# A change to a kernel

A Trainium2 kernel in Tile for eight cores. Each change is traced through the code before it is run; then its result is given, and at the end why.

## The inputs

From the reference program:

~~~python
D_MODEL = 2048
BATCH = 1
SEQ = 512
DEPTH = 1
HEAD_DIM = 128
CONV_WIDTH = D_MODEL // 2
CONV_GROUPS = CONV_WIDTH // HEAD_DIM
DIL_PAIRS = ((128, 1), (512, 4), (2048, 16))
N_DIL = len(DIL_PAIRS)
HEADS_PER_DIL = (D_MODEL // 2) // HEAD_DIM
N_PAT_HEADS = N_DIL * HEADS_PER_DIL
ATTN_OUT_WIDTH = HEADS_PER_DIL * HEAD_DIM
MIX_WIDTH = CONV_WIDTH + ATTN_OUT_WIDTH
QKV_WIDTH = N_PAT_HEADS * HEAD_DIM
PROJ_WIDTH = 3 * CONV_WIDTH + 3 * QKV_WIDTH
SPLITS = [CONV_WIDTH, 2 * CONV_WIDTH, 3 * CONV_WIDTH,
          3 * CONV_WIDTH + QKV_WIDTH, 3 * CONV_WIDTH + 2 * QKV_WIDTH]
D_FF = 256 * (-(-(8 * D_MODEL) // (3 * 256)))
N_BUCKETS = 32
MAX_DISTANCE = 2048
BLK = 128
LN_EPS = 1e-5
ALPHA = (2 * DEPTH) ** 0.25
BETA = (8 * DEPTH) ** -0.25
kernel_name = "hybrid_conv_dilated_attn_deepnorm_layer"
_drawn_inputs = setup_float32
def setup_float32(seed: int = 0) -> dict:
    key = jax.random.key(0)
    ks = jax.random.split(key, 13)
    f32 = jnp.float32
    col_scale = jnp.concatenate([
        jnp.full((CONV_WIDTH,), BETA, f32),
        jnp.ones((2 * CONV_WIDTH + 2 * QKV_WIDTH,), f32),
        jnp.full((QKV_WIDTH,), BETA, f32)])
    return {
        "x": jax.random.normal(ks[0], (BATCH, SEQ, D_MODEL), f32),
        "w_in": jax.random.normal(ks[1], (DEPTH, D_MODEL, PROJ_WIDTH), f32) * (D_MODEL ** -0.5) * col_scale,
        "conv_mix_w": jax.random.normal(ks[2], (DEPTH, 3, CONV_WIDTH), f32) * (3 ** -0.5),
        "w_out": jax.random.normal(ks[3], (DEPTH, MIX_WIDTH, D_MODEL), f32) * (MIX_WIDTH ** -0.5) * BETA,
        "ln1_g": 1.0 + 0.02 * jax.random.normal(ks[4], (DEPTH, D_MODEL), f32),
        "ln1_b": 0.02 * jax.random.normal(ks[5], (DEPTH, D_MODEL), f32),
        "w_up": jax.random.normal(ks[6], (DEPTH, D_MODEL, 2 * D_FF), f32) * (D_MODEL ** -0.5) * BETA,
        "ffn_conv_w": jax.random.normal(ks[7], (DEPTH, 3, 2 * D_FF), f32) * (3 ** -0.5),
        "ffn_conv_b": 0.02 * jax.random.normal(ks[8], (DEPTH, 2 * D_FF), f32),
        "w_down": jax.random.normal(ks[9], (DEPTH, D_FF, D_MODEL), f32) * (D_FF ** -0.5) * BETA,
        "ln2_g": 1.0 + 0.02 * jax.random.normal(ks[10], (DEPTH, D_MODEL), f32),
        "ln2_b": 0.02 * jax.random.normal(ks[11], (DEPTH, D_MODEL), f32),
        "rel_bias": 0.2 * jax.random.normal(ks[12], (N_BUCKETS, N_PAT_HEADS), f32),
    }
def setup_float32(seed=0):
    import zlib
    import numpy as np
    out = dict(_drawn_inputs(seed))
    spreads = {}
    factors = {'ln1_g': 7.775,
     'ln1_b': 7.433,
     'ffn_conv_b': 8.0,
     'ln2_g': 8.202,
     'ln2_b': 8.328,
     'rel_bias': 8.0}
    for name, (base, spread) in spreads.items():
        noise = np.random.default_rng([zlib.crc32(name.encode()), seed]).standard_normal(out[name].shape)
        drawn = base * np.exp(spread * noise) if base else spread * noise
        out[name] = __import__('jax').numpy.asarray(drawn.astype(out[name].dtype))
    for name, factor in factors.items():
        out[name] = (out[name] * factor).astype(out[name].dtype)
    return out
def setup_inputs():
    return {k: jnp.asarray(v).astype(jnp.bfloat16) for k, v in setup_float32(0).items()}
~~~

## The kernel

This version passes the check below.

~~~python
import math
import ml_dtypes
import numpy as np
import concourse.bass as bass
from concourse import mybir
ALL = [list(range(8))]
BF = mybir.dt.bfloat16
F32 = mybir.dt.float32
ALU = mybir.AluOpType
ACT = mybir.ActivationFunctionType
AX = mybir.AxisListType
D = 2048
S = 512
HALF = 256
HD = 128
DILS = (1, 4, 16)
DFF = 5632
FC = DFF // 8
KT = D // 128
ALPHA = 2.0 ** 0.25
SCALE = HD ** -0.5
EPS = 1e-5
NEG = -1e30
def input_shard_spec():
    return {}
def _bucket(dist):
    n = np.maximum(dist, 1).astype(np.float32)
    large = 16 + (np.log(n / 16) / math.log(2048 / 16) * 16).astype(np.int32)
    large = np.minimum(large, 31)
    return np.where(dist < 16, dist, large).astype(np.int32)
def _onehot():
    m = np.zeros((33, 3, 640), np.float32)
    dist = 511 - np.arange(640)
    for g, dil in enumerate(DILS):
        ok = (dist >= 0) & (dist % dil == 0) & (dist // dil <= 128)
        b = _bucket(np.clip(dist, 0, None))
        for j in range(640):
            m[b[j] if ok[j] else 32, g, j] = 1.0
    return m.astype(ml_dtypes.bfloat16)
def kernel(tc, ins, outs):
    nc = tc.nc
    out = outs[0]
    x, w_in, w_up = ins["x"], ins["w_in"], ins["w_up"]
    pid = nc.sync.partition_id()
    gpid = nc.gpsimd.partition_id()
    ET = mybir.EngineType
    SYNC = mybir.DependencyInfo(mybir.DependencyClass.Sync, mybir.DependencyReason.DATA)
    def after(later, earlier):
        tc.add_manual_dep(later.ins, earlier.ins.name, SYNC, reason="paces the weight loads")
    bf16 = ml_dtypes.bfloat16
    onehot_d = nc.inline_tensor(_onehot(), name="onehot_c")
    ident_d = nc.inline_tensor(np.eye(128).astype(bf16), name="ident_c")
    flip_d = nc.inline_tensor(np.eye(128)[::-1].copy().astype(bf16), name="flip_c")
    p = np.arange(128)
    blk = ((p[:, None] // 8) == (p[None, :] // 8)).astype(np.float32) / D
    blk_d = nc.inline_tensor(blk, name="blk_c")
    sel = np.zeros((32, 4, 128), np.float32)
    for i in range(4):
        for c in range(8):
            sel[8 * i + c, i, c::8] = 1.0
    sel_d = nc.inline_tensor(sel.astype(bf16), name="sel_c")
    scr = nc.dram_tensor("bias_scr", [3, 640], BF)
    O_WIN, O_XT, O_WUP, O_HT, O_R1, O_WOUT = 0, 49152, 65536, 110592, 126976, 143360
    O_STRIP = O_WOUT + 8192
    O_QK = O_STRIP + 3072
    O_V = O_QK + 6144
    O_CV = O_V + 3072
    O_Y = O_CV + 5152
    O_S = O_Y + 2048
    O_PART = O_S + 5120 + 2 * 2560 + 2560
    O_MISC = O_PART + 2 * 4096
    O_FF = O_QK + 1024
    O_UB = O_WOUT
    MAIN = O_MISC
    with (
        tc.sbuf_pool(name="main", bufs=1) as mp,
        tc.sbuf_pool(name="small", bufs=1) as sp,
        tc.psum_pool(name="ps", bufs=1) as pp,
        tc.manual_schedule(engines={ET.PE, ET.DVE, ET.Activation, ET.Pool, ET.SP}),
    ):
        def T(shape, dt, off, name):
            return mp.tile(shape, dt, name=name, offset=off)
        def psum(tag, shape=(128, 512), dt=F32):
            n = {"mm": 3, "s": 2, "pt": 1, "y": 1, "misc": 1}[tag]
            return pp.tile(list(shape), dt, tag=tag, bufs=n, name="ps_" + tag)
        loads = []
        def paced(dma, gate=None):
            if len(loads) >= 2:
                after(dma, loads[-2])
            if gate is not None:
                after(dma, gate)
            loads.append(dma)
        def wload(tile, base):
            return nc.sync.dma_start(
                tile,
                w_in[0, :, bass.ds(pid * 128 + base, 128)].rearrange("(k p) c -> p k c", p=128),
            )
        xs = [T([128, D], BF, O_WUP + 4096 * t, f"xs{t}") for t in range(4)]
        wq = [T([128, KT, 128], BF, O_WIN + 4096 * i, f"wq{i}") for i in range(6)]
        wv = T([128, 3, KT, 128], BF, O_WIN + 4096 * 6, "wv")
        wc = [T([128, KT, 128], BF, O_WIN + 4096 * (9 + i), f"wc{i}") for i in range(3)]
        ident = sp.tile([128, 128], BF, name="ident")
        nc.scalar.dma_start(ident[:], ident_d[:, :])
        tbl = sp.tile([33, 3], BF, name="tbl")
        nc.vector.memset(tbl[32:33, :], NEG)
        with nc.allow_non_contiguous_dma(reason="32 table entries"):
            for g in range(3):
                nc.gpsimd.dma_start(tbl[0:32, g:g + 1], ins["rel_bias"][:, bass.ds(gpid + g * 8, 1)])
        def xload(t):
            return nc.sync.dma_start(xs[t][:], x[0, t * 128:(t + 1) * 128, :])
        xload(0)
        xload(1)
        xload(2)
        dq0 = wload(wq[0][:], 3072)
        loads.append(xload(3))
        oh = T([33, 3, 640], BF, O_PART, "oh")
        nc.scalar.dma_start(oh[:], onehot_d[:, :, :])
        flip = sp.tile([128, 128], BF, name="flip")
        nc.scalar.dma_start(flip[:], flip_d[:, :])
        dq1 = wload(wq[1][:], 6144)
        after(dq1, dq0)
        loads.append(dq1)
        for g in (1, 2):
            paced(wload(wq[2 * g][:], 3072 + g * 1024))
            paced(wload(wq[2 * g + 1][:], 6144 + g * 1024))
        for g in range(3):
            paced(wload(wv[:, g], 9216 + g * 1024))
        for i in range(3):
            paced(wload(wc[i][:], 1024 * (0, 2, 1)[i]))
        blk_s = sp.tile([128, 128], F32, name="blk")
        sel_s = sp.tile([32, 4, 128], BF, name="sel")
        gbr = T([32, 256], BF, O_PART + 7680, "gbr")
        cwm = sp.tile([3, 128], BF, name="cwm")
        cwr = sp.tile([44, 128], BF, name="cwr")
        def col(tap, i):
            return 40 + tap if i == 5 else (5 * tap + i if i < 5 else 20 + 5 * tap + i - 6)
        def param_loads():
            nc.gpsimd.dma_start(blk_s[:], blk_d[:, :])
            nc.gpsimd.dma_start(sel_s[:], sel_d[:, :, :])
            for i, n in enumerate(("ln1_g", "ln1_b", "ln2_g", "ln2_b")):
                nc.gpsimd.dma_start(gbr[8 * i:8 * i + 8, :], ins[n][0, :].rearrange("(c f) -> c f", c=8))
            nc.gpsimd.dma_start(cwm[:], ins["conv_mix_w"][0, :, bass.ds(gpid * 128, 128)])
            fw, fb = ins["ffn_conv_w"], ins["ffn_conv_b"]
            for part in range(2):
                base = part * DFF
                for t in range(3):
                    nc.gpsimd.dma_start(
                        cwr[20 * part + 5 * t:20 * part + 5 * t + 5, :],
                        fw[0, t, bass.ds(gpid * FC + base, 640)].rearrange("(i c) -> i c", c=128),
                    )
                nc.gpsimd.dma_start(
                    cwr[20 * part + 15:20 * part + 20, :],
                    fb[0, bass.ds(gpid * FC + base, 640)].rearrange("(i c) -> i c", c=128),
                )
                nc.gpsimd.dma_start(
                    cwr[40:43, 64 * part:64 * part + 64], fw[0, :, bass.ds(gpid * FC + base + 640, 64)]
                )
                nc.gpsimd.dma_start(
                    cwr[43:44, 64 * part:64 * part + 64], fb[0:1, bass.ds(gpid * FC + base + 640, 64)]
                )
        wout = T([128, 2, D], BF, O_WOUT, "wout")
        for i in range(2):
            paced(nc.sync.dma_start(wout[:, i, :], ins["w_out"][0, bass.ds(pid * 128 + 1024 * i, 128), :]))
        xres = [sp.tile([128, 256], BF, name=f"xres{t}") for t in range(4)]
        for t in range(4):
            paced(nc.sync.dma_start(
                xres[t][:], x[0, bass.ds(pid * 16 + t * 128, 16), :].rearrange("p (c f) -> (p c) f", c=8)
            ))
        xT = T([128, KT, S], BF, O_XT, "xT")
        qk = [T([128, S], BF, O_QK + 1024 * i, f"qk{i}") for i in range(6)]
        def xpose(t):
            for k0, n, tag, eng in (
                (0, 8, "s", nc.vector.tensor_copy),
                (8, 5, ("pt", "misc")[t % 2], nc.scalar.copy),
                (13, 3, "s", nc.vector.tensor_copy),
            ):
                pt = psum(tag, (128, n, 128), BF)
                for j in range(n):
                    k = k0 + j
                    nc.tensor.transpose(pt[:, j, :], xs[t][:, k * 128:(k + 1) * 128], ident[:])
                eng(xT[:, k0:k0 + n, t * 128:(t + 1) * 128], pt[:])
        def evict_qk(i, ps):
            if i % 2 == 0:
                nc.scalar.mul(qk[i][:], ps[:], SCALE)
            else:
                nc.vector.tensor_copy(qk[i][:], ps[:])
        def proj_qk(i):
            ps = psum("mm")
            for k in range(KT):
                nc.tensor.matmul(ps[:], wq[i][:, k, :], xT[:, k, :], start=k == 0, stop=k == KT - 1)
            evict_qk(i, ps)
        warm = T([128, 256], BF, O_S + 7168, "warm")
        nc.vector.memset(warm[:], 0.0)
        def keep_warm(n):
            ps = psum("y", (128, 256))
            for _ in range(n):
                nc.tensor.matmul(ps[:], warm[:, 0:128], warm[:], start=True, stop=True)
        keep_warm(14)
        xpose(0)
        xpose(1)
        ps0 = psum("mm")
        def proj_q0(t):
            sl = slice(t * 128, (t + 1) * 128)
            for k in range(KT):
                nc.tensor.matmul(ps0[:, sl], wq[0][:, k, :], xT[:, k, sl], start=k == 0, stop=k == KT - 1)
        xpose(2)
        keep_warm(8)
        proj_q0(0)
        proj_q0(1)
        proj_q0(2)
        xpose(3)
        proj_q0(3)
        evict_qk(0, ps0)
        bvec = T([1, 3, 640], BF, O_PART + 3840, "bvec")
        def bias_row(g, tags):
            for hh in range(2):
                ps = psum(tags[hh], (1, 320))
                nc.tensor.matmul(ps[:], tbl[:, g:g + 1], oh[:, g, hh * 320:(hh + 1) * 320], start=True, stop=True)
                eng = (nc.vector.tensor_copy, nc.scalar.copy)[hh]
                eng(bvec[:, g, hh * 320:(hh + 1) * 320], ps[:])
        bias_row(0, ("s", "s"))
        proj_qk(1)
        bias_row(1, ("s", "s"))
        bias_row(2, ("y", "misc"))
        nc.gpsimd.dma_start(scr[:, :].unsqueeze(0), bvec[:])
        strips = T([128, 3, 512], BF, O_STRIP, "strips")
        rows = T([128, 3, 512], BF, O_S, "rows")
        nc.gpsimd.dma_start(rows[:], bass.AP(scr, 0, [[1, 128], [640, 3], [1, 512]]))
        param_loads()
        mhalf = sp.tile([128, 2], F32, name="mhalf")
        nc.gpsimd.memset(mhalf[:], -0.5)
        proj_qk(2)
        proj_qk(3)
        proj_qk(4)
        proj_qk(5)
        for g in range(3):
            ps = psum(("s", "s", "misc")[g])
            nc.tensor.matmul(ps[:], flip[:], rows[:, g, :], start=True, stop=True)
            nc.vector.tensor_copy(strips[:, g, :], ps[:])
        GB = sp.tile([128, 4, 256], BF, name="GB")
        cw = sp.tile([128, 47], F32, name="cw")
        def params():
            for i in range(2):
                ps = psum("mm")
                for j in range(2):
                    nc.tensor.matmul(
                        ps[:, 256 * j:256 * j + 256], sel_s[:, 2 * i + j, :], gbr[:], start=True, stop=True
                    )
                nc.scalar.copy(GB[:, 2 * i:2 * i + 2, :].rearrange("p a b -> p (a b)"), ps[:])
            ps = psum("misc", (128, 48), BF)
            nc.tensor.transpose(ps[:, 0:44], cwr[:], ident[0:44, 0:44])
            nc.tensor.transpose(ps[:, 44:47], cwm[:], ident[0:3, 0:3])
            nc.vector.tensor_copy(cw[:], ps[:, 0:47])
        V = T([128, 4, 384], BF, O_V, "V")
        u_sb = T([128, S], BF, O_CV, "u_sb")
        tcv = T([128, S + 8], F32, O_CV + 1024, "tcv")
        ccv = T([128, S], F32, O_CV + 1024 + 2080, "ccv")
        yT = [T([128, S], BF, O_Y + 1024 * i, f"yT{i}") for i in range(2)]
        nc.vector.memset(tcv[:, 0:2], 0.0)
        def v_tile(t):
            ps = psum("mm")
            for k in range(KT):
                nc.tensor.matmul(
                    ps[:, 0:384], xT[:, k, t * 128:(t + 1) * 128], wv[:, :, k, :], start=k == 0, stop=k == KT - 1
                )
            nc.scalar.copy(V[:, t, :], ps[:, 0:384])
        def conv(i, h):
            lo, hi = h * HALF, (h + 1) * HALF
            ps = psum("mm")
            for k in range(KT):
                nc.tensor.matmul(ps[:, 0:HALF], wc[i][:, k, :], xT[:, k, lo:hi], start=k == 0, stop=k == KT - 1)
            if i == 0:
                nc.scalar.copy(u_sb[:, lo:hi], ps[:, 0:HALF])
            elif i == 1:
                nc.vector.tensor_tensor(tcv[:, 2 + lo:2 + hi], u_sb[:, lo:hi], ps[:, 0:HALF], ALU.mult)
                c_ = ccv[:, lo:hi]
                nc.scalar.activation(c_, tcv[:, lo:hi], ACT.Identity, scale=cw[:, 44:45])
                for tap in (1, 2):
                    nc.vector.scalar_tensor_tensor(
                        c_, tcv[:, lo + tap:hi + tap], cw[:, 44 + tap:45 + tap], c_, ALU.mult, ALU.add
                    )
            else:
                nc.vector.tensor_tensor(yT[0][:, lo:hi], ccv[:, lo:hi], ps[:, 0:HALF], ALU.mult)
        att = {}
        def scores(n):
            spans, off = [], 0
            for g in range(3):
                k0 = max(0, n - 1) if g == 0 else 0
                spans.append((g, k0, off))
                off += 128 * (n + 1 - k0)
            W = off
            s_sb = T([128, 1280], F32, O_WUP + 34816 + 5120 * (n % 2), f"s_sb{n}")
            for g, k0, o in spans:
                w = 128 * (n + 1 - k0)
                ps = psum(("s", "s", "y")[g])
                nc.tensor.matmul(
                    ps[:, 0:w], qk[2 * g][:, n * 128:(n + 1) * 128], qk[2 * g + 1][:, k0 * 128:(n + 1) * 128],
                    start=True, stop=True,
                )
                nc.vector.tensor_tensor(s_sb[:, o:o + w], ps[:, 0:w], strips[:, g, 512 - w:512], ALU.add)
            st = sp.tile([128, 4], F32, tag="attst", bufs=2, name="attst")
            nc.vector.reduce_max(st[:, 0:1], s_sb[:, 0:W], axis=AX.X, negate=True)
            P = T([128, W], BF, O_S + (0, 768, 2304, 4352)[n], f"P{n}")
            nc.scalar.activation(P[:], s_sb[:, 0:W], ACT.Exp, bias=st[:, 0:1], accum_out=st[:, 1:2])
            att[n] = (P, [(g, k0 + j, o + 128 * j) for g, k0, o in spans for j in range(n + 1 - k0)], st)
        def scaleP(n):
            P, blocks, st = att[n]
            nc.vector.reciprocal(st[:, 2:3], st[:, 1:2])
            nc.vector.tensor_scalar(P[:], P[:], st[:, 2:3], None, ALU.mult)
        def probsT(n):
            P, blocks, _ = att[n]
            PT = T([128, 1280], BF, O_S + 6912 + 2560 * (n % 2), f"PT{n}")
            half = (len(blocks) + 1) // 2
            for b0, nb, tag in ((0, half, "pt"), (half, len(blocks) - half, "misc")):
                pt = psum(tag, (128, 1024), BF)
                for j in range(nb):
                    o = blocks[b0 + j][2]
                    nc.tensor.transpose(pt[:, j * 128:(j + 1) * 128], P[:, o:o + 128], ident[:])
                eng = nc.vector.tensor_copy if b0 == 0 else nc.scalar.copy
                eng(PT[:, b0 * 128:(b0 + nb) * 128], pt[:, 0:nb * 128])
            att[n] = (PT, blocks)
        def values(n):
            PT, blocks = att[n]
            py = psum("y", (128, 128))
            for i, (g, kb, o) in enumerate(blocks):
                nc.tensor.matmul(
                    py[:], V[:, kb, g * 128:(g + 1) * 128], PT[:, i * 128:(i + 1) * 128],
                    start=i == 0, stop=i == len(blocks) - 1,
                )
            nc.scalar.copy(yT[1][:, n * 128:(n + 1) * 128], py[:])
        npart = [0]
        def send_tile(cc, sem, recv, lhs, rhs, ks, t, late=False, fine=False, hook=None):
            part = T([128, 8, 256], BF, O_PART + 4096 * (npart[0] % 2), f"part{npart[0]}")
            npart[0] += 1
            inc = 0
            pss = {}
            def mms(c, idx):
                for j in idx:
                    k = ks[j]
                    nc.tensor.matmul(
                        pss[c][:], lhs(k)[:, t * 128:(t + 1) * 128], rhs(k, c), start=j == 0, stop=j == len(ks) - 1
                    )
            last = len(ks) - 1
            if late:
                for c in range(3):
                    pss[c] = psum("mm")
                    mms(c, range(last))
            for c in range(4):
                if c not in pss:
                    pss[c] = psum("mm")
                    mms(c, range(last))
                mms(c, (last,))
                ps = pss[c]
                dst = part[:, 2 * c:2 * c + 2, :].rearrange("p a b -> p (a b)")
                if fine and c == 3:
                    nc.scalar.copy(dst[:, 0:256], ps[:, 0:256])
                    nc.vector.tensor_copy(dst[:, 256:512], ps[:, 256:512])
                elif fine or c % 2 == 0:
                    nc.scalar.copy(dst, ps[:])
                else:
                    nc.vector.tensor_copy(dst, ps[:])
                if fine:
                    for e in (2 * c, 2 * c + 1):
                        inc += cc.remote_dma_broadcast_einops(
                            recv[e:128:8, :, :], part[:, e, :], remote_sem=sem, rearrange="R (S p) f -> S p R f"
                        )
                if hook is not None:
                    hook(c)
            if not fine:
                inc = cc.remote_dma_broadcast_einops(
                    recv[:], part[:], remote_sem=sem, rearrange="R (S p) c f -> S (p c) R f"
                )
            cc.wait_inc(sem, inc, acquire=[recv[:]])
        ln = {}
        stats = {}
        def norm_a(key, n, j, recv, resid, on_pe=False):
            if j == 0:
                stats[key] = sp.tile([128, 5, n], F32, tag=f"lnst{n}", bufs=2, name="lnst")
            st = stats[key]
            z = sp.tile([128, 256], F32, tag="z", bufs=4, name="z")
            zz = sp.tile([128, 256], F32, tag="zz", bufs=2, name="zz")
            if on_pe:
                ps = psum("y", (128, 256))
                for r in range(8):
                    nc.tensor.matmul(ps[:], ident[:], recv[:, r, :], start=r == 0, stop=r == 7)
                acc = ps[:]
            else:
                nc.vector.tensor_reduce(zz[:], recv[:].rearrange("p r f -> p f r"), AX.X, ALU.add)
                acc = zz[:]
            nc.vector.scalar_tensor_tensor(z[:], resid[:], ALPHA, acc, ALU.mult, ALU.add, accum_out=st[:, 0, j:j + 1])
            zq = sp.tile([128, 256], F32, tag="zq", bufs=2, name="zq")
            nc.scalar.activation(zq[:], z[:], ACT.Square, accum_out=st[:, 1, j:j + 1])
            ln[key, j] = z
        def norm_b(key, n, gi, outs_, tag="misc"):
            st = stats[key]
            pm = psum(tag, (128, 2, n))
            nc.tensor.matmul(pm[:], blk_s[:], st[:, 0:2, :], start=True, stop=True)
            nc.vector.tensor_copy(st[:, 2, :], pm[:, 0, :])
            nc.vector.tensor_tensor(st[:, 3, :], st[:, 2, :], st[:, 2, :], ALU.mult)
            nc.vector.scalar_tensor_tensor(st[:, 4, :], pm[:, 1, :], EPS, st[:, 3, :], ALU.add, ALU.subtract)
            nc.gpsimd.tensor_tensor(st[:, 4, :], st[:, 4, :], mhalf[:, 0:n], ALU.pow)
            for j in range(n):
                z = ln[key, j]
                nc.vector.scalar_tensor_tensor(z[:], z[:], st[:, 2, j:j + 1], GB[:, gi, :], ALU.subtract, ALU.mult)
            for j in range(n):
                z = ln[key, j]
                nc.vector.scalar_tensor_tensor(
                    outs_[j][:], z[:], st[:, 4, j:j + 1], GB[:, gi + 1, :], ALU.mult, ALU.add
                )
        h1 = [sp.tile([128, 256], BF, name=f"h1_{t}") for t in range(4)]
        hT = [T([128, 8, 512], BF, O_HT + 8192 * h, f"hT{h}") for h in range(2)]
        recv1 = [T([128, 8, 256], BF, O_R1 + 4096 * t, f"recv1_{t}") for t in range(4)]
        def gather_h(cc, sem, h):
            hs = sp.tile([128, 2, 8, 2, 16], BF, tag="hs", bufs=2, name="hs")
            for t in range(2):
                hh = h1[2 * h + t]
                pt = psum(("misc", "pt")[t], (128, 2, 128), BF)
                for j in range(2):
                    nc.tensor.transpose(pt[:, j, :], hh[:, j * 128:(j + 1) * 128], ident[:])
                src = pt[:].rearrange("d j (p c) -> d j c p", c=8)
                for j in range(2):
                    if t == 0:
                        nc.vector.tensor_copy(hs[:, j, :, t, :], src[:, j])
                    else:
                        nc.scalar.copy(hs[:, j, :, t, :], src[:, j])
            inc = cc.remote_dma_broadcast_einops(
                hT[h][:], hs[:].rearrange("d j c t p -> d (j c t p)"), remote_sem=sem, repeat="R p f -> S p R f"
            )
            cc.wait_inc(sem, inc, acquire=[hT[h][:]])
        wup = [T([128, 4, 2 * FC], BF, O_WUP + 11264 * q, f"wup{q}") for q in range(4)]
        wdn = T([128, 6, D], BF, O_WIN, "wdn")
        actT = T([128, 6, S], BF, O_WIN + 24576 + 32768, "actT")
        ub = T([128, 11, S + 2], BF, O_UB, "ub")
        nff = [0]
        def load_up(q, gate=None):
            rows_ = slice(q * 512, (q + 1) * 512)
            for (dst0, src0, n) in ((0, 0, 704), (768, DFF, 640), (704, DFF + 640, 64)):
                paced(nc.sync.dma_start(
                    wup[q][:, :, dst0:dst0 + n],
                    w_up[0, rows_, bass.ds(pid * FC + src0, n)].rearrange("(k p) c -> p k c", p=128),
                ), gate)
        def load_down(gate):
            for i in range(5):
                paced(nc.sync.dma_start(wdn[:, i, :], ins["w_down"][0, bass.ds(pid * FC + i * 128, 128), :]), gate)
            paced(nc.sync.dma_start(wdn[0:64, 5, :], ins["w_down"][0, bass.ds(pid * FC + 640, 64), :]), gate)
        def up_conv(i, h):
            lo, hi = h * HALF, (h + 1) * HALF
            ps = psum(("mm", "s")[nff[0] % 2])
            po = ps[:, 0:HALF].rearrange("c (t r p) -> c t r p", t=2, r=8)
            hv = hT[h][:].rearrange("d r (j c t p) -> d j c t r p", j=2, c=8, t=2)
            for kt in range(KT):
                nc.tensor.matmul(
                    po, wup[kt // 4][:, kt % 4, i * 128:(i + 1) * 128], hv[:, kt % 2, kt // 2], start=kt == 0, stop=kt == KT - 1
                )
            nc.scalar.copy(ub[:, i, 2 + lo:2 + hi], ps[:, 0:HALF])
            cv = T([128, HALF], F32, O_FF + 1024 * (nff[0] % 6), f"cv{nff[0]}")
            nff[0] += 1
            nc.scalar.activation(
                cv[:], ps[:, 0:HALF], ACT.Identity, bias=cw[:, col(3, i):col(3, i) + 1],
                scale=cw[:, col(2, i):col(2, i) + 1],
            )
            for tap in (1, 0):
                nc.vector.scalar_tensor_tensor(
                    cv[:], ub[:, i, tap + lo:tap + hi], cw[:, col(tap, i):col(tap, i) + 1], cv[:], ALU.mult, ALU.add
                )
            return cv
        pend = []
        def gate_flush():
            while pend:
                i, h, ca, cg = pend.pop()
                lo, hi = h * HALF, (h + 1) * HALF
                sg = sp.tile([128, HALF], BF, tag="sg", bufs=2, name="sg")
                if cg is None:
                    nc.scalar.activation(sg[0:64, :], ca[64:128, :], ACT.Silu)
                    nc.vector.tensor_tensor(actT[0:64, 5, lo:hi], ca[0:64, :], sg[0:64, :], ALU.mult)
                else:
                    nc.scalar.activation(sg[:], cg[:], ACT.Silu)
                    nc.vector.tensor_tensor(actT[:, i, lo:hi], ca[:], sg[:], ALU.mult)
        def up_pair(i, h):
            ca = up_conv(i, h)
            gate_flush()
            cg = None if i == 5 else up_conv(6 + i, h)
            pend.append((i, h, ca, cg))
        def store(t, fin):
            nc.sync.dma_start(
                out[0, t * 128:(t + 1) * 128, :].rearrange("(r p) (c f) -> (p c) r f", r=8, c=8), fin[:]
            )
        mix = (lambda k: yT[k], lambda k, c: wout[:, k, c * 512:(c + 1) * 512], (1, 0))
        down = (lambda k: actT[:, k, :], lambda k, c: wdn[:, k, c * 512:(c + 1) * 512], (5, 0, 1, 2, 3, 4))
        v_tile(0)
        scores(0)
        v_tile(1)
        scores(1)
        scaleP(0)
        params()
        conv(0, 0)
        nc.gpsimd.memset(wdn[64:128, 5, :], 0.0)
        probsT(0)
        scores(2)
        scaleP(1)
        conv(1, 0)
        values(0)
        probsT(1)
        conv(2, 0)
        values(1)
        scaleP(2)
        with tc.collective(
            replica_groups=ALL, shared_outs=[r[:] for r in recv1] + [hT[0][:]], sems=5
        ) as cc:
            load_up(0)
            load_up(1)
            send_tile(cc, cc.sems[0], recv1[0], *mix, 0)
            send_tile(cc, cc.sems[1], recv1[1], *mix, 1)
            scores(3)
            scaleP(3)
            for q in (2, 3):
                load_up(q, cc.last_trigger)
            v_tile(2)
            norm_a("mA", 2, 0, recv1[0], xres[0])
            norm_a("mA", 2, 1, recv1[1], xres[1])
            v_tile(3)
            probsT(2)
            conv(0, 1)
            values(2)
            probsT(3)
            norm_b("mA", 2, 0, h1[0:2], "s")
            conv(1, 1)
            values(3)
            gather_h(cc, cc.sems[4], 0)
            conv(2, 1)
            send_tile(cc, cc.sems[2], recv1[2], *mix, 2, late=True)
            send_tile(cc, cc.sems[3], recv1[3], *mix, 3)
            load_down(cc.last_trigger)
            nc.gpsimd.memset(actT[64:128, 5, :], 0.0)
            nc.vector.memset(ub[:, :, 0:2], 0.0)
            up_pair(5, 0)
            norm_a("mB", 2, 0, recv1[2], xres[2])
            up_pair(0, 0)
            norm_a("mB", 2, 1, recv1[3], xres[3])
            up_pair(1, 0)
            up_pair(2, 0)
            norm_b("mB", 2, 0, h1[2:4])
            up_pair(3, 0)
            up_pair(4, 0)
            gate_flush()
        recv3 = [T([128, 8, 256], BF, O_WIN + 24576 + 4096 * t, f"recv3_{t}") for t in range(4)]
        fin = [T([128, 8, 256], BF, O_WIN + 40960 + 4096 * t, f"fin{t}") for t in range(4)]
        h2 = [T([128, 256], BF, O_XT + 14336 + 512 * t, f"h2_{t}") for t in range(4)]
        def finish(cc, t):
            inc = cc.remote_dma_broadcast_einops(
                fin[t][:], h2[t][:], remote_sem=cc.sems[4 + t], repeat="R p f -> S p R f"
            )
            cc.wait_inc(cc.sems[4 + t], inc, acquire=[fin[t][:]])
            store(t, fin[t])
        with tc.collective(
            replica_groups=ALL, shared_outs=[r[:] for r in recv3] + [f[:] for f in fin] + [hT[1][:]], sems=9
        ) as cc:
            send_tile(cc, cc.sems[0], recv3[0], *down, 0, late=True)
            gather_h(cc, cc.sems[8], 1)
            send_tile(cc, cc.sems[1], recv3[1], *down, 1)
            up_pair(5, 1)
            norm_a("fA", 2, 0, recv3[0], h1[0])
            up_pair(0, 1)
            norm_a("fA", 2, 1, recv3[1], h1[1])
            up_pair(1, 1)
            up_pair(2, 1)
            norm_b("fA", 2, 2, h2[0:2])
            up_pair(3, 1)
            finish(cc, 0)
            finish(cc, 1)
            up_pair(4, 1)
            gate_flush()
            send_tile(cc, cc.sems[2], recv3[2], *down, 2, late=True)
            def hook(c):
                if c == 2:
                    norm_a("fC", 1, 0, recv3[2], h1[2])
            send_tile(cc, cc.sems[3], recv3[3], *down, 3, fine=True, hook=hook)
            norm_b("fC", 1, 2, h2[2:3])
            finish(cc, 2)
            norm_a("fD", 1, 0, recv3[3], h1[3], on_pe=True)
            norm_b("fD", 1, 2, h2[3:4])
            finish(cc, 3)
~~~

## The check

Each version is built for the chip and then run in the instruction-level simulator with its race detector on. The run must end, and the outputs must be finite and agree with the reference within bounds. A version can fail by a data race, a semaphore race, a deadlock, NaN or inf, wrong values, a read of memory that it has not written, or a refusal by the build. The simulator fills memory that was never written with NaN and refuses most reads of bytes that still belong to an earlier tile. Tile gives a tile its slot at its first write; tiles of one tag take their slots in the order in which the code first writes them, while other ready work may be reordered; a deadlock over slots is found when the kernel is built.

## Change 1, to the kernel above

~~~diff
--- before.py
+++ after.py
@@ -90,10 +90,12 @@
             if gate is not None:
                 after(dma, gate)
             loads.append(dma)
-        def wload(tile, base):
+        def wload(tile, base, k0=0, n=KT):
             return nc.sync.dma_start(
-                tile,
-                w_in[0, :, bass.ds(pid * 128 + base, 128)].rearrange("(k p) c -> p k c", p=128),
+                tile[:, k0:k0 + n, :],
+                w_in[0, k0 * 128:(k0 + n) * 128, bass.ds(pid * 128 + base, 128)].rearrange(
+                    "(k p) c -> p k c", p=128
+                ),
             )
         xs = [T([128, D], BF, O_WUP + 4096 * t, f"xs{t}") for t in range(4)]
         wq = [T([128, KT, 128], BF, O_WIN + 4096 * i, f"wq{i}") for i in range(6)]
@@ -108,23 +110,21 @@
                 nc.gpsimd.dma_start(tbl[0:32, g:g + 1], ins["rel_bias"][:, bass.ds(gpid + g * 8, 1)])
         def xload(t):
             return nc.sync.dma_start(xs[t][:], x[0, t * 128:(t + 1) * 128, :])
-        xload(0)
-        xload(1)
-        xload(2)
-        dq0 = wload(wq[0][:], 3072)
-        loads.append(xload(3))
+        for t in range(4):
+            xload(t)
+        for k0 in range(0, KT, 4):
+            loads.append(wload(wq[0], 3072, k0, 4))
         oh = T([33, 3, 640], BF, O_PART, "oh")
+        flip = sp.tile([128, 128], BF, name="flip")
+        for k0 in (0, 8):
+            paced(wload(wq[1], 6144, k0, 8))
         nc.scalar.dma_start(oh[:], onehot_d[:, :, :])
-        flip = sp.tile([128, 128], BF, name="flip")
         nc.scalar.dma_start(flip[:], flip_d[:, :])
-        dq1 = wload(wq[1][:], 6144)
-        after(dq1, dq0)
-        loads.append(dq1)
         for g in (1, 2):
             paced(wload(wq[2 * g][:], 3072 + g * 1024))
             paced(wload(wq[2 * g + 1][:], 6144 + g * 1024))
         for g in range(3):
-            paced(wload(wv[:, g], 9216 + g * 1024))
+            paced(wload(wv[:, g, :, :], 9216 + g * 1024))
         for i in range(3):
             paced(wload(wc[i][:], 1024 * (0, 2, 1)[i]))
         blk_s = sp.tile([128, 128], F32, name="blk")
@@ -196,21 +196,9 @@
             for _ in range(n):
                 nc.tensor.matmul(ps[:], warm[:, 0:128], warm[:], start=True, stop=True)
         keep_warm(14)
-        xpose(0)
-        xpose(1)
-        ps0 = psum("mm")
-        def proj_q0(t):
-            sl = slice(t * 128, (t + 1) * 128)
-            for k in range(KT):
-                nc.tensor.matmul(ps0[:, sl], wq[0][:, k, :], xT[:, k, sl], start=k == 0, stop=k == KT - 1)
-        xpose(2)
-        keep_warm(8)
-        proj_q0(0)
-        proj_q0(1)
-        proj_q0(2)
-        xpose(3)
-        proj_q0(3)
-        evict_qk(0, ps0)
+        for t in range(4):
+            xpose(t)
+        proj_qk(0)
         bvec = T([1, 3, 640], BF, O_PART + 3840, "bvec")
         def bias_row(g, tags):
             for hh in range(2):
@@ -329,7 +317,7 @@
                 )
             nc.scalar.copy(yT[1][:, n * 128:(n + 1) * 128], py[:])
         npart = [0]
-        def send_tile(cc, sem, recv, lhs, rhs, ks, t, late=False, fine=False, hook=None):
+        def send_tile(cc, sem, recv, lhs, rhs, ks, t, late=False, fine=False):
             part = T([128, 8, 256], BF, O_PART + 4096 * (npart[0] % 2), f"part{npart[0]}")
             npart[0] += 1
             inc = 0
@@ -350,26 +338,38 @@
                     pss[c] = psum("mm")
                     mms(c, range(last))
                 mms(c, (last,))
-                ps = pss[c]
                 dst = part[:, 2 * c:2 * c + 2, :].rearrange("p a b -> p (a b)")
-                if fine and c == 3:
-                    nc.scalar.copy(dst[:, 0:256], ps[:, 0:256])
-                    nc.vector.tensor_copy(dst[:, 256:512], ps[:, 256:512])
-                elif fine or c % 2 == 0:
-                    nc.scalar.copy(dst, ps[:])
+                if c % 2 == 0:
+                    nc.scalar.copy(dst, pss[c][:])
                 else:
-                    nc.vector.tensor_copy(dst, ps[:])
+                    nc.vector.tensor_copy(dst, pss[c][:])
                 if fine:
                     for e in (2 * c, 2 * c + 1):
                         inc += cc.remote_dma_broadcast_einops(
                             recv[e:128:8, :, :], part[:, e, :], remote_sem=sem, rearrange="R (S p) f -> S p R f"
                         )
-                if hook is not None:
-                    hook(c)
             if not fine:
                 inc = cc.remote_dma_broadcast_einops(
                     recv[:], part[:], remote_sem=sem, rearrange="R (S p) c f -> S (p c) R f"
                 )
+            cc.wait_inc(sem, inc, acquire=[recv[:]])
+        def send_last(cc, sem, recv, lhs, rhs, ks, t, hooks):
+            part = T([128, 8, 256], BF, O_PART + 4096 * (npart[0] % 2), f"part{npart[0]}")
+            npart[0] += 1
+            inc = 0
+            for e in range(8):
+                ps = psum(("mm", "s")[e % 2], (128, 256))
+                for j, k in enumerate(ks):
+                    nc.tensor.matmul(
+                        ps[:], lhs(k)[:, t * 128:(t + 1) * 128], rhs(k, e // 2)[:, 256 * (e % 2):256 * (e % 2) + 256],
+                        start=j == 0, stop=j == len(ks) - 1,
+                    )
+                nc.scalar.copy(part[:, e, :], ps[:])
+                inc += cc.remote_dma_broadcast_einops(
+                    recv[e:128:8, :, :], part[:, e, :], remote_sem=sem, rearrange="R (S p) f -> S p R f"
+                )
+                if e in hooks:
+                    hooks[e]()
             cc.wait_inc(sem, inc, acquire=[recv[:]])
         ln = {}
         stats = {}
@@ -396,7 +396,7 @@
             pm = psum(tag, (128, 2, n))
             nc.tensor.matmul(pm[:], blk_s[:], st[:, 0:2, :], start=True, stop=True)
             nc.vector.tensor_copy(st[:, 2, :], pm[:, 0, :])
-            nc.vector.tensor_tensor(st[:, 3, :], st[:, 2, :], st[:, 2, :], ALU.mult)
+            nc.vector.tensor_tensor(st[:, 3, :], st[:, 2, :], pm[:, 0, :], ALU.mult)
             nc.vector.scalar_tensor_tensor(st[:, 4, :], pm[:, 1, :], EPS, st[:, 3, :], ALU.add, ALU.subtract)
             nc.gpsimd.tensor_tensor(st[:, 4, :], st[:, 4, :], mhalf[:, 0:n], ALU.pow)
             for j in range(n):
@@ -481,9 +481,10 @@
             gate_flush()
             cg = None if i == 5 else up_conv(6 + i, h)
             pend.append((i, h, ca, cg))
-        def store(t, fin):
+        def store(t, fin, p0=0, np_=16):
+            for_out = out[0, t * 128:(t + 1) * 128, :].rearrange("(r p) (c f) -> p c r f", r=8, c=8)
             nc.sync.dma_start(
-                out[0, t * 128:(t + 1) * 128, :].rearrange("(r p) (c f) -> (p c) r f", r=8, c=8), fin[:]
+                for_out[p0:p0 + np_].rearrange("p c r f -> (p c) r f"), fin[8 * p0:8 * p0 + 8 * np_]
             )
         mix = (lambda k: yT[k], lambda k, c: wout[:, k, c * 512:(c + 1) * 512], (1, 0))
         down = (lambda k: actT[:, k, :], lambda k, c: wdn[:, k, c * 512:(c + 1) * 512], (5, 0, 1, 2, 3, 4))
@@ -511,16 +512,17 @@
             load_up(1)
             send_tile(cc, cc.sems[0], recv1[0], *mix, 0)
             send_tile(cc, cc.sems[1], recv1[1], *mix, 1)
+            sent = cc.last_trigger
+            load_up(2, sent)
+            v_tile(2)
+            probsT(2)
             scores(3)
             scaleP(3)
-            for q in (2, 3):
-                load_up(q, cc.last_trigger)
-            v_tile(2)
+            load_up(3, sent)
+            v_tile(3)
             norm_a("mA", 2, 0, recv1[0], xres[0])
+            conv(0, 1)
             norm_a("mA", 2, 1, recv1[1], xres[1])
-            v_tile(3)
-            probsT(2)
-            conv(0, 1)
             values(2)
             probsT(3)
             norm_b("mA", 2, 0, h1[0:2], "s")
@@ -546,17 +548,20 @@
         recv3 = [T([128, 8, 256], BF, O_WIN + 24576 + 4096 * t, f"recv3_{t}") for t in range(4)]
         fin = [T([128, 8, 256], BF, O_WIN + 40960 + 4096 * t, f"fin{t}") for t in range(4)]
         h2 = [T([128, 256], BF, O_XT + 14336 + 512 * t, f"h2_{t}") for t in range(4)]
-        def finish(cc, t):
-            inc = cc.remote_dma_broadcast_einops(
-                fin[t][:], h2[t][:], remote_sem=cc.sems[4 + t], repeat="R p f -> S p R f"
-            )
-            cc.wait_inc(cc.sems[4 + t], inc, acquire=[fin[t][:]])
-            store(t, fin[t])
+        def finish(cc, t, nparts=1):
+            n = 128 // nparts
+            for q in range(nparts):
+                f, sem = fin[t][n * q:n * q + n], cc.sems[4 + t + q]
+                inc = cc.remote_dma_broadcast_einops(
+                    f, h2[t][n * q:n * q + n, :], remote_sem=sem, repeat="R p f -> S p R f"
+                )
+                cc.wait_inc(sem, inc, acquire=[f])
+                store(t, fin[t], q * n // 8, n // 8)
         with tc.collective(
-            replica_groups=ALL, shared_outs=[r[:] for r in recv3] + [f[:] for f in fin] + [hT[1][:]], sems=9
+            replica_groups=ALL, shared_outs=[r[:] for r in recv3] + [f[:] for f in fin] + [hT[1][:]], sems=10
         ) as cc:
             send_tile(cc, cc.sems[0], recv3[0], *down, 0, late=True)
-            gather_h(cc, cc.sems[8], 1)
+            gather_h(cc, cc.sems[9], 1)
             send_tile(cc, cc.sems[1], recv3[1], *down, 1)
             up_pair(5, 1)
             norm_a("fA", 2, 0, recv3[0], h1[0])
@@ -570,13 +575,13 @@
             finish(cc, 1)
             up_pair(4, 1)
             gate_flush()
-            send_tile(cc, cc.sems[2], recv3[2], *down, 2, late=True)
-            def hook(c):
-                if c == 2:
-                    norm_a("fC", 1, 0, recv3[2], h1[2])
-            send_tile(cc, cc.sems[3], recv3[3], *down, 3, fine=True, hook=hook)
-            norm_b("fC", 1, 2, h2[2:3])
+            send_tile(cc, cc.sems[2], recv3[2], *down, 2, late=True, fine=True)
+            hooks = {
+                4: lambda: norm_a("fC", 1, 0, recv3[2], h1[2]),
+                6: lambda: norm_b("fC", 1, 2, h2[2:3]),
+            }
+            send_last(cc, cc.sems[3], recv3[3], *down, 3, hooks)
             finish(cc, 2)
             norm_a("fD", 1, 0, recv3[3], h1[3], on_pe=True)
             norm_b("fD", 1, 2, h2[3:4])
-            finish(cc, 3)
+            finish(cc, 3, 2)
~~~

### Trace

1. Hunks in order.
- `wload` gains `k0`, `n`; it slices the tile and the rows of `w_in`.
- The head loads: `wq[0]` in four chunks of 4, `wq[1]` in two of 8, pacing list changed, `oh`/`flip` DMAs after them; `wv[:, g, :, :]`.
- `proj_q0` and `keep_warm(8)` go; four `xpose`, then `proj_qk(0)`.
- `send_tile` loses `hook` and the split copy; `send_last` is new, tags "mm"/"s", shape (128,256).
- `norm_b` reads `pm[:, 0, :]` as second factor.
- `store` takes a partition part.
- First collective: `load_up(2)`, `v_tile(2)`, `probsT(2)`, `scores(3)`, `scaleP(3)`, `load_up(3)`, `v_tile(3)` and `conv(0, 1)` move.
- `finish` in parts; `sems=10`; gather on `sems[9]`; tile 2 sent fine; hooks at e=4 and e=6.

2. Head loads. For `wq[0]`, k0 = 0, 4, 8, 12: destination `tile[:, k0:k0+4, :]` and rows `k0*128` to `k0*128+512`, rearranged to [128, 4, 128]. The shapes agree, and together the chunks cover k 0 to 15. `wq[1]`: 0..7 and 8..15. Other callers pass an AP of rank 3 with defaults 0 and 16; `wv[:, g, :, :]` drops g and is [128, 16, 128].

3. Can `paced` index too short a list, or wait on a later DMA? `loads` holds four entries when the first `paced` runs; `loads[-2]` is the k0=8 chunk, issued earlier on the same queue. Every later edge also points backward, so no cycle. The removed `after(dq1, dq0)` only paced the loads. `oh` and `flip` are still written ahead of `bias_row` and the flip matmuls.

4. Projection 0. `xpose(0..3)` fills every `xT[:, k, t*128..]` by groups 0..7, 8..12, 13..15. `proj_qk(0)` then runs one group, start at k=0 over a whole (128,512) bank, and `evict_qk(0, ps)` writes `qk[0]`. No name `ps0` remains elsewhere. `warm` keeps `keep_warm(14)` only.

5. First collective, SBUF. `wup[2]` spans 88064..99328, `wup[3]` 99328..110592. `s_sb` for odd n is at 65536+34816+5120 = 105472..110592, for even n 100352..105472. Does the earlier `load_up(2, sent)` land on a live `s_sb`? It ends at 99328, below 100352. `wup[3]` does overlap, but `load_up(3, sent)` is still written after `scores(3)`, whose Exp is the last reader of `s_sb3`.

6. Attention buffers in the new order. P2 is at O_S+2304..4352, P3 at 4352..6912, PT2 at 6912..9472, PT3 at 9472..12032. `probsT(2)` ahead of `scores(3)` writes PT2 where PT0 was, and `values(0)` read PT0 earlier. P3 touches neither P2 nor PT2. `attst` has two slots: st3 takes st1's, whose last use is `scaleP(1)`, earlier; st2 was last used in `scaleP(2)`, also earlier.

7. Readers after the move. `values(2)` needs V tiles 0..2 and PT2: `v_tile(2)` and `probsT(2)` precede it. `values(3)` needs V 3: `v_tile(3)` precedes. `conv(1, 1)` needs `u_sb` columns 256..511 from `conv(0, 1)`, still ahead. `att[2]` becomes a pair in `probsT(2)`, and only `values(2)` reads it later; `scaleP(3)` uses `att[3]` while it is a triple, and `probsT(3)` follows.

8. Could the order wedge? SP waits in `load_up(3)` for the Exp of `scores(3)`; that needs PE, DVE and ACT work, and those of its inputs that SP loads were loaded earlier in the SP stream. `sent` is the trigger after tile 1, the same one that gated the loads before. No wait points forward.

9. `norm_b`: `st[:, 2, :]` in SBUF times `pm[:, 0, :]` in PSUM. Two PSUM tensor inputs would be a fault, since the Trainium skill says that the second then reads as zeros; here only one is in PSUM. The value is the same mean, so the square is unchanged.

10. `send_last`. e=0: tag mm, `rhs(k,0)[:, 0:256]`; e=1: tag s, columns 256..511; e=5: `e//2`=2, second half; e=7: `e//2`=3, columns 1792..2047 of `wdn`. These are the columns of `part[:, e, :]`. Each group is 6 matmuls with start at k=5 and one bank per tile, so no two open groups share a bank. Tags total 3+2+1+1+1 = 8 banks, unchanged. `part7` uses the odd slot, last used by `part5`. The wait takes the summed `inc` of eight sends.

11. Tile 2 with `late=True, fine=True`: c=0..2 hold the three mm slots until their last matmul; c=3 asks after c=0 is copied, since `mms(c, (last,))` and the copy of c=0 come first. Eight sends to `recv[e:128:8]` cover partitions e, e+8, ..., all 128. That form is the one tile 3 had.

12. Hooks. `norm_a("fC")` at e=4 waits for `recv3[2]`, whose eight sends every core issues before its `send_last`; a core stalled there has already sent what its peers need. `norm_b("fC")` at e=6 puts a PE matmul on "misc" and a Pool pow, fed by the DVE and ACT work of e=4. Then e=7 goes on. `h2[2]` is written before `finish(cc, 2)`.

13. `finish(cc, 3, 2)`: n=64; q=0 uses `sems[7]` and partitions 0..63, q=1 `sems[8]` and 64..127. t=0,1,2 use 4, 5, 6, gather 9, sends 0..3: no sharing, and 10 covers index 9. Is a partial `acquire=[f]` enough? It names exactly the bytes that the following `store` reads, and both halves lie in the shared `fin[3][:]`. How the builder matches parts is not printed.

14. `store`: `for_out` has strides p 2048, c 256, r 16*2048, f 1. Merging p and c works because 8*256 = 2048. For q=1: p0=8, np_=8, `fin[64:128]`, rows r*16+8..15. Partition 8p+c matches the row order of `h2`. With defaults it is the old whole store.

15. Weighing: no traced step leads to a fault. The riskiest new access is the half-tile broadcast and store of `fin[3]`, closed by `cc.wait_inc(sem, inc, acquire=[f])` on its own semaphore ahead of each `store`. Next is `wup[3]` over `s_sb3`, closed by the placement of `load_up(3, sent)` after `scores(3)`. The forecast is that it passes, with remaining doubt on the builder's handling of partial acquires.

Verdict before the run: it passes the check (chance of passing: 85 in 100).

### Result

The version passed the check.

## Why change 1 passed

A near version deadlocked:

~~~text
concourse.bass_interp.DeadlockException: Deadlock detected!
Tile ps_y_804 (needed by I-805, InstMatmult from kernel.py::314) is waiting for a slot of tag 'y' of pool 'ps' (bufs=1); all of that tag's slots are held by ps_y_746.
Tile s_sb3_739 (needed by I-742, InstTensorTensor from kernel.py::288) is waiting for a slot of tag 'offset=105472 bytes=5120 bufs=1 align_bytes=32' of pool 'main' (bufs=1); live tiles on the bytes of that tag's free slots: wup3_465.
If the tiles on a line above must be live at the same time, raise bufs= for their tag or give some of them another tag.
[cut]
~~~

From that version to this one:

~~~diff
--- before.py
+++ after.py
@@ -513,10 +513,11 @@
             send_tile(cc, cc.sems[0], recv1[0], *mix, 0)
             send_tile(cc, cc.sems[1], recv1[1], *mix, 1)
-            for q in (2, 3):
-                load_up(q, cc.last_trigger)
+            sent = cc.last_trigger
+            load_up(2, sent)
             v_tile(2)
             probsT(2)
             scores(3)
             scaleP(3)
+            load_up(3, sent)
             v_tile(3)
             norm_a("mA", 2, 0, recv1[0], xres[0])
~~~

The risky place is `load_up(3, sent)`. `wup[3]` lies at 65536 + 33792 = 99328 to 110592, and `s_sb3` at 65536 + 34816 + 5120 = 105472 to 110592, so all 5120 bytes of `s_sb3` lie inside it. In this version `scores(3)` is written first, so `s_sb3` gets its bytes, is read by the reduction and the Exp, and is released; only then does `load_up(3, sent)` fill `wup[3]`.

The near version ran both loads in the loop `for q in (2, 3)` ahead of `scores(3)`. Its message says that I-742, the add that first writes `s_sb3`, found `wup3_465` live on those bytes. The code's last readers of `wup[3]` are the `up_conv` matmuls, written after `scores(3)`. Likely `ps_y_746` is the third score tile, whose DVE add stands behind I-742, and I-805 is the matmul of `values(2)` that wants the one "y" slot. The PE then stops before any `up_conv`, and `wup[3]` is never released.

The deciding rule, from the code's offsets and the message: a tile waits for the last use of the tiles that were first written before it on its bytes, so the first write of `s_sb3` must be written ahead of the load of `wup[3]`, which then waits for its last use. The kernel before change 1 kept this by having `scores(3)` before the loop.

The trace in hindsight. The forecast was right. Step 5 decided it, with step 8: it computed both ranges, saw that they overlap and closed the question with `load_up(3, sent)` placed after `scores(3)`. The near version's message bears out exactly that pair, although step 15 ranked it second to the halves of `fin[3]`. Step 11 is off in one clause: the three mm tiles hold their slots until their copies have read them, not only until their last matmul; its next clause, that c=3 asks after c=0 is copied, is right. Step 13 left open how partial `acquire=[f]` is matched, since that is not printed; the pass shows only that this use of it runs clean in the simulator, and the chip was not run.

To carry over. When a change moves a weight load whose fixed offset covers bytes of a scratch tile, check that the load is written after that scratch tile's first write; otherwise the scratch tile can wait on weights whose own readers come later.
